# A change to a kernel

A Trainium2 kernel in Tile. Each change is traced through the code before it is run; then its result is given, and at the end why.

## The inputs

From the reference program:

~~~python
D_MODEL = 1024
BATCH = 1
SEQ = 512
DEPTH = 1
CHUNK = 64
MAX_STREAM_CHUNKS = 64
POOL_WINDOWS = (2, 4, 8, 16)
POOL_GROUPS = len(POOL_WINDOWS)
D_POOL = D_MODEL // 2
POOL_GW = D_POOL // POOL_GROUPS
D_CONV = D_MODEL // 2
CONV_WIDTH = 31
N_HEADS = 8
QK_NOPE = 64
QK_ROPE = 32
V_HEAD = 64
Q_LORA = 384
KV_LORA = 256
ROPE_THETA = 10000.0
Q_BLOCK = 128
N_BRANCH = 3
OFF_CONV = D_POOL
OFF_Q = OFF_CONV + 2 * D_CONV
OFF_KV = OFF_Q + Q_LORA
OFF_KR = OFF_KV + KV_LORA
OFF_GATE = OFF_KR + QK_ROPE
D_IN = OFF_GATE + N_BRANCH * D_MODEL
IN_SPLITS = (OFF_CONV, OFF_Q, OFF_KV, OFF_KR, OFF_GATE)
N_EXPERTS = 16
N_GROUPS = 4
EXPERTS_PER_GROUP = N_EXPERTS // N_GROUPS
TOPK_GROUPS = 1
TOP_K = 2
D_EXPERT = 512
MOE_BLOCK = 128
D_PLE = 256
DEEPNORM_ALPHA = (2 * DEPTH) ** 0.25
DEEPNORM_BETA = (8 * DEPTH) ** -0.25
LN_EPS = 1e-5
RMS_EPS = 1e-6
DEPTH_2 = 2
N_EVEN = (DEPTH_2 + 1) // 2
N_ODD = DEPTH_2 // 2
ALPHA = (2 * DEPTH_2) ** 0.25
BETA = (8 * DEPTH_2) ** -0.25
def setup_inputs(seed=0):
    out = dict(first_inputs(seed))
    for name, value in second_inputs(seed + 1).items():
        if name != "x":
            out[name + "_2"] = value
    return out
def setup_inputs(seed=0):
    import zlib
    import numpy as np
    out = dict(_drawn_inputs(seed))
    spreads = {}
    factors = {'conv_ln_b': 3.173,
     'q_norm_g': 5.097,
     'kv_norm_g': 4.255,
     'ssm_conv_b_2': 8.0,
     'ssm_d_2': 3.714,
     'ssm_norm_g_2': 8.0,
     'ffn_conv_b_2': 8.0}
    for name, (base, spread) in spreads.items():
        noise = np.random.default_rng([zlib.crc32(name.encode()), seed]).standard_normal(out[name].shape)
        drawn = base * np.exp(spread * noise) if base else spread * noise
        out[name] = jnp.asarray(drawn.astype(out[name].dtype))
    for name, factor in factors.items():
        out[name] = (out[name] * factor).astype(out[name].dtype)
    return out
~~~

## The kernel

This version passes the check below. Parts that the changes do not touch are left out, as marked.

~~~python
import heapq
from collections import deque
from contextlib import ExitStack
from itertools import chain, islice
import concourse.bass as bass
import concourse.tile as tile
from concourse import mybir
F32 = mybir.dt.float32
F32R = mybir.dt.float32r
BF16 = mybir.dt.bfloat16
I32 = mybir.dt.int32
AF = mybir.ActivationFunctionType
# ... lines 13 to 17 left out
S = 512
D = 1024
NT = S // P
# ... lines 21 to 38 left out
def drain(gen):
    for _ in gen:
        pass
class Prog:
    def __init__(self, ctx, tc, a, out):
# ... lines 44 to 55 left out
        self.put_off, self.busy, self.order = [], False, 0
# ... lines 57 to 67 left out
    def after(self, us, fn, key=None):
        heapq.heappush(self.put_off, (self.clock + us, self.order, fn, key))
        self.order += 1
    def step(self):
        _, _, fn, key = heapq.heappop(self.put_off)
# ... lines 73 to 76 left out
    def tick(self, us):
        self.clock += us
        if not self.busy:
            while self.spread and self.clock >= self.spread_at:
                self.spread_at = max(self.spread_at, self.clock - 2.0) + self.spread_gap
                self.spread.popleft()()
            while self.put_off and self.put_off[0][0] <= self.clock:
                self.step()
    def flush(self, key=None):
        while self.put_off and (key is None or any(p[3] == key for p in self.put_off)):
            self.step()
    def weave(self, main, fill, ratio):
        credit, t = 0.0, self.clock
        for _ in main:
            credit += (self.clock - t) * ratio
            while credit > 0.0:
# ... lines 93 to 97 left out
    def new_x(self):
        self.x = [self.f4(F32R, name="x") for _ in range(4)]
# ... lines 100 to 148 left out
    def split(self, hi, lo, src, scale=None):
# ... lines 150 to 182 left out
    def ahead(self, gen, n):
        q = deque()
        for x in gen:
            q.append(x)
            if len(q) > n:
                yield q.popleft()
        while q:
            yield q.popleft()
    def primed(self, gen, n):
# ... lines 192 to 195 left out
        yield from gen
# ... lines 197 to 222 left out
    def a_first(self, wts):
        ps = [self.psum() for _ in wts]
# ... lines 225 to 242 left out
    def b_tiles(self, w, col, n=512):
        ps = [self.psum()[:, :n] for _ in range(NT)]
# ... lines 245 to 250 left out
        for tt in range(NT):
# ... lines 252 to 289 left out
    def finish(self, w, korder, lhs, h, alpha, gb, post, scales=None):
# ... lines 291 to 293 left out
        st = [self.small([P, 2, 6], "fst", bufs=5) for _ in range(NT)]
# ... lines 295 to 298 left out
        for half in range(2):
            ko = korder[half]
            first, last = ko[0], ko[-1] + 1
            ps = [self.psum() for _ in range(NT)]
            n = len(ko) - (4 if half else 1)
            for _ in range(n):
# ... lines 305 to 308 left out
            ks = [x for _ in range(len(ko) - n) for x in next(seq)]
# ... lines 310 to 323 left out
    def ffn(self, l, h, post):
# ... lines 325 to 328 left out
        with self.tc.tile_pool(name=f"ffn{l}", bufs=1) as fp:
# ... lines 330 to 347 left out
            for i in range(NF):
                if i == 0:
                    first = deque(self.a_first([next(seq) for _ in range(4)]))
# ... lines 351 to 357 left out
                hid.append((hh, hl))
# ... lines 359 to 375 left out
    def thin(self, sp, w, then):
# ... lines 377 to 383 left out
        for k in range(KD):
            for i, x in enumerate(self.xk(k)):
# ... lines 386 to 397 left out
    def ssm(self, h, post):
# ... lines 399 to 402 left out
        with self.tc.tile_pool(name="ssm", bufs=1) as sp:
# ... lines 404 to 406 left out
            def steps(raw):
# ... lines 408 to 424 left out
                self.after(11.0, lambda: sums(dA.rearrange("p t h -> p (t h)")))
            def sums(dA):
# ... lines 427 to 447 left out
            xsf = [self.f4p.tile([P, 2, SSM_W], F32, name="xs", tag="f4") for _ in range(2)]
# ... lines 449 to 461 left out
            first = self.a_first([next(seq) for _ in range(4)])
# ... lines 463 to 541 left out
            ya = [self.f4(F32R, name="ya") for _ in range(4)]
            def shortconv():
                seq = self.a_seq([(w, o + i * P, KD, 1) for i in range(8) for o in (1024, 2048, 0)])
                for i in range(8):
                    ps = yield from self.a_gen(next(seq), self.xk, KD)
                    ch = T([P, S], "tmp", bufs=4)
                    nc.scalar.copy(ch, ps)
                    ps = yield from self.a_gen(next(seq), self.xk, KD)
# ... lines 550 to 552 left out
                    for tap, sh in ((1, 1), (0, 2)):
                        nc.vector.scalar_tensor_tensor(cc[:, sh:], ch[:, :S - sh], self.cv("scw", tap * 8 + i), cc[:, sh:],
                                                       op0=OP.mult, op1=OP.add)
                    ps = yield from self.a_gen(next(seq), self.xk, KD)
                    nc.vector.tensor_tensor(cc, cc, ps, op=OP.mult)
                    self.split(ya[i // 4][:, i % 4, :], ya[2 + i // 4][:, i % 4, :], cc)
            fill = shortconv()
            for _ in range(14):
                next(fill)
            self.flush()
            self.weave(scan(), fill, 3.2)
            drain(fill)
            def gated(tt, half, ps):
                th = T([P, S], "tmp", bufs=4)
                nc.scalar.activation(th, ps, AF.Tanh, scale=0.5)
                nc.vector.scalar_tensor_tensor(th, th, 1.0, ps, op0=OP.add, op1=OP.mult)
                xg = xs(tt)[:, half * 512:(half + 1) * 512]
                nc.vector.tensor_tensor(xg, xg, th, op=OP.mult)
                ssq = self.small([P, 1], "ssq")
                nc.scalar.activation(th, xg, AF.Square, scale=0.5, accum_out=ssq)
                nc.vector.tensor_scalar(ssq, ssq, 1.0 / 512.0, None, op0=OP.mult)
                rs = self.small([P, 1], "zrs")
                self.rsqrt(rs, ssq, LN_EPS)
                nc.vector.tensor_scalar(xg, xg, rs, 0.5, op0=OP.mult, op1=OP.mult)
            for tt, ps in enumerate(self.b_tiles(w, 3072)):
                gated(tt, 0, ps)
            for tt, ps in self.b_rows(w, 3072 + 512):
                gated(tt, 1, ps)
                self.after(6.0, lambda tt=tt: self.to_xT(xs(tt), tt))
            gb = self.ln_rows(a["ln_mix_g_2"][0], a["ln_mix_b_2"][0], sp, "bc")
            lhs = lambda k, sl: (ya[k // 4][:, k % 4, sl], ya[2 + k // 4][:, k % 4, sl]) if k < 8 else \
                self.xs(k - 8, sl)
            sc = lambda k: None if k < 8 else [self.cv("sng", k - 8 + q) for q in range(2)]
            k0, k1 = list(range(0, 8, 2)), list(range(8, 16, 2))
            fin = self.finish(wo, [k0 + k1, k1 + k0], lhs, h, ALPHA_2, gb, post, sc)
            for _ in range(16):
                next(fin)
            self.flush()
            drain(fin)
    def rope_tables(self, sp):
        nc = self.nc
        v = nc.vector
        tmp = sp.tile([P, S], F32, name="z", tag="z", bufs=2)
        pi = tmp[:, 192:192 + NT].bitcast(I32)
        nc.sync.dma_start(pi, self.a["positions"].rearrange("b (t p) -> p (b t)", p=P))
        pf = tmp[:, 200:200 + NT]
        v.tensor_copy(pf, pi)
        fr = tmp[:, 208:224]
        for j in range(16):
            nc.gpsimd.memset(fr[:, j:j + 1], ROPE_THETA ** (-2.0 * j / 32))
        SH = [P, NT, 16]
        ang, n, r = (tmp[:, i * 64:(i + 1) * 64].rearrange("p (t j) -> p t j", j=16) for i in range(3))
        v.tensor_tensor(ang, pf[:, :, None].to_broadcast(SH), fr[:, None, :].to_broadcast(SH), op=OP.mult)
        v.tensor_scalar(n, ang, 1.0 / TWO_PI, MAGIC, op0=OP.mult, op1=OP.add)
        v.tensor_scalar(n, n, MAGIC, None, op0=OP.subtract)
        v.scalar_tensor_tensor(r, n, -TP1, ang, op0=OP.mult, op1=OP.add)
        v.scalar_tensor_tensor(r, n, -TP2, r, op0=OP.mult, op1=OP.add)
        v.scalar_tensor_tensor(r, n, -TP3, r, op0=OP.mult, op1=OP.add)
        def wrap(x):
            v.tensor_scalar(n, x, PI_LO, -TWO_PI, op0=OP.is_gt, op1=OP.mult)
            v.tensor_tensor(x, x, n, op=OP.add)
            v.tensor_scalar(n, x, -PI_LO, TWO_PI, op0=OP.is_lt, op1=OP.mult)
            v.tensor_tensor(x, x, n, op=OP.add)
            v.tensor_scalar(x, x, PI_LO, -PI_LO, op0=OP.min, op1=OP.max)
        cs = sp.tile([P, NT, 2, 16], F32, name="cs")
        sn = sp.tile([P, NT, 2, 16], F32, name="sn")
        wrap(r)
        nc.scalar.activation(sn[:, :, 1, :], r, AF.Sin)
        v.tensor_scalar(sn[:, :, 0, :], sn[:, :, 1, :], -1.0, None, op0=OP.mult)
        v.tensor_scalar(r, r, TWO_PI / 4, None, op0=OP.add)
        wrap(r)
        nc.scalar.activation(cs[:, :, 0, :], r, AF.Sin)
        v.tensor_copy(cs[:, :, 1, :], cs[:, :, 0, :])
        return cs, sn
    def rope(self, sp, out, x, cs, sn, n):
        v = self.nc.vector
        xv = x.rearrange("p h (s j) -> p h s j", j=16)
        t = out.rearrange("p h (s j) -> p h s j", j=16)
        u = sp.tile([P, 4, 2, 16], F32, name="rpu", tag="rpu", bufs=1)[:, :n]
        v.tensor_tensor(t, xv, cs[:, None, :, :].to_broadcast([P, n, 2, 16]), op=OP.mult)
# ... lines 633 to 641 stand in the diff
            ps = self.psum()[:8, :P]
            self.tr(ps, sm, self.ident)
            r = sp.tile([P, S], F32, name="rsum", tag="rsum", bufs=1)
            t = r[0:8, 0:P]
            nc.scalar.copy(t, ps)
            d = self.dram.tile([2, S], F32, name=f"rows{self.pairs}")
            self.pairs += 1
            nc.gpsimd.dma_start(d.rearrange("j (t q) -> (j t) q", q=P), t)
            for j in range(2):
                nc.gpsimd.dma_start(r[j * 64:(j + 1) * 64, :], d[j:j + 1, :].to_broadcast([64, S]))
            return lambda: scale(pr, r)
        for i in range(n + 2):
# ... lines 654 to 660 stand in the diff
                nc.vector.tensor_reduce(mx, sc[:, :nk], axis=AX.X, op=OP.max, negate=True)
# ... lines 662 to 681 stand in the diff
    def mixer(self, x, h, post):
        nc, a, tc = self.nc, self.a, self.tc
        v = nc.vector
        w = a["w_in"][0]
        hd = self.dram.tile([S, D], F32, name="hin")
        with tc.tile_pool(name="mix", bufs=1) as sp:
            T = lambda shape, name, dt=F32, bufs=1: sp.tile(shape, dt, name=name, tag=name, bufs=bufs)
            tmp = lambda dt=F32: T([P, S], "tmp", dt, bufs=5)
            h0 = self.new_h()
            gb = self.f4p.tile([P, 2, D], F32, name="gb", tag="f4")
            for tt in range(NT):
                nc.sync.dma_start(h0[tt], x[tt * P:(tt + 1) * P, :])
                if tt < 2:
                    self.row(gb[:, tt, :], a[("ln_in_g", "ln_in_b")[tt]], D)
            for tt in range(NT):
                st = self.small([P, 2, 6], "fst", bufs=5)
                for q in range(2):
                    v.bn_stats(st[:, q, :], h0[tt][:, q * 512:(q + 1) * 512])
                self.ln_apply(h0[tt], st, gb)
                self.after(0.0, lambda tt=tt: self.to_xT(h0[tt], tt), ("x", tt))
            cqh, cql, ckv = self.f4(F32R, "cqh"), self.f4(F32R, "cql"), self.f4(F32R, "ckv")
            kr = T([P, NT, 32], "kr")
            def latent(ps, n, scale, hi, lo, tt, wait):
                t, u = tmp(), tmp()
                sq = self.small([P, 1], "lsq")
                nc.scalar.activation(t[:, :n], ps[:, :n], AF.Square, accum_out=sq)
                rs = self.small([P, 1], "lrs")
                v.tensor_scalar(sq, sq, 1.0 / n, None, op0=OP.mult)
                self.rsqrt(rs, sq, RMS_EPS)
                if scale != 1.0:
                    v.tensor_scalar(rs, rs, scale, None, op0=OP.mult)
                nc.scalar.activation(u[:, :n], ps[:, :n], AF.Copy, scale=rs)
                def turn():
                    pt = self.psum().rearrange("p (k c) -> p k c", c=P)
                    m = n // P
                    for k in range(m):
                        self.tr(pt[:, k, :], u[:, k * P:(k + 1) * P], self.ident)
                    sl = slice(tt * P, (tt + 1) * P)
                    self.split(hi[:, :m, sl], lo[:, :m, sl], pt[:, :m, :])
                self.after(wait, turn)
            for tt, ps in self.b_rows(w, 1536, 384):
                if tt == 0:
                    params = self.param_loads()
                latent(ps, 384, 96.0 ** -0.5, cqh, cql, tt, 5.0)
            for tt in range(NT):
                nc.sync.dma_start(hd[tt * P:(tt + 1) * P, :], h0[tt])
            self.param_columns(params)
            cs, sn = self.rope_tables(sp)
            for tt, ps in enumerate(self.b_tiles(w, 1920, 288)):
                self.rope(sp, kr[:, tt:tt + 1, :], ps[:, 256:288].rearrange("p (h j) -> p h j", h=1),
                          cs[:, tt], sn[:, tt], 1)
                latent(ps, 256, 1.0, ckv[:, 0:2], ckv[:, 2:4], tt, 4.0 + 2.5 * tt)
            self.ye = self.dram.tile([2 * S + CAP, D], F32, name="ye")
            z = tmp()
            nc.gpsimd.memset(z, 0.0)
            for half in range(2):
                nc.sync.dma_start(self.ye[:2 * S, half * 512:(half + 1) * 512].rearrange("(a p) c -> p a c", p=P),
                                  z[:, None, :].to_broadcast([P, 2 * NT, 512]))
            oa = self.f4(F32, "oa")
            def heads_weights(g):
                wq = self.b_chunk(a["w_uq"][0], 0, g * 384, [self.cv("qng", k) for k in range(2)], n=384)
                wq += self.b_chunk(a["w_uq"][0], 2, g * 384, [self.cv("qng", 2)], n=384, kt=1)
                return wq, self.b_chunk(a["w_ukv"][0], 0, g * 512, [self.cv("kng", k) for k in range(2)])
            def project(wq, wk):
                qT, kT = T([P, 4, S], "qT"), T([P, 4, S], "kT")
                vt = T([P, NT, 2, 256], "vt", F32R)
                def turn(src, dst, sl):
                    pt = self.psum().rearrange("p (k c) -> p k c", c=P)
                    for j in range(4):
                        self.tr(pt[:96, j, :], src[:, j, :], self.ident)
                    nc.scalar.copy(dst[:96, :, sl], pt[:96])
                for tt in range(NT):
                    sl = slice(tt * P, (tt + 1) * P)
                    pq, pk = self.psum()[:, :384], self.psum()
                    for k, wh, wl in wq:
                        self.mm3(pq, cqh[:, k, sl], cql[:, k, sl], wh, wl, k == 0, k == 2)
                    for k, wh, wl in wk:
                        self.mm3(pk, ckv[:, k, sl], ckv[:, 2 + k, sl], wh, wl, k == 0, k == 1)
                    pq = pq.rearrange("p (h j) -> p h j", j=96)
                    pk = pk.rearrange("p (h j) -> p h j", j=128)
                    qt, kt = T([P, 4, 96], "qt", bufs=2), T([P, 4, 96], "kt", bufs=2)
                    nc.scalar.copy(qt[:, :, 0:64], pq[:, :, 0:64])
                    self.rope(sp, qt[:, :, 64:96], pq[:, :, 64:96], cs[:, tt], sn[:, tt], 4)
                    nc.scalar.copy(kt[:, :, 0:64], pk[:, :, 0:64])
                    nc.gpsimd.tensor_copy(kt[:, :, 64:96], kr[:, tt:tt + 1, :].to_broadcast([P, 4, 32]))
                    y, x = vt[:, tt], pk.rearrange("p (n j) c -> p n j c", j=2)[:, :, :, 64:128]
                    nc.scalar.copy(y[:, :, 64:192].rearrange("p n (j c) -> p n j c", c=64), x)
                    for j in range(2):
                        v.tensor_tensor(y[:, :, 192 * j:192 * j + 64], x[:, :, j, :],
                                        y[:, :, 64 + 64 * j:128 + 64 * j].bitcast(F32), op=OP.subtract)
                    self.after(2.0, lambda qt=qt, sl=sl: turn(qt, qT, sl))
                    self.after(2.0, lambda kt=kt, sl=sl: turn(kt, kT, sl))
                return qT, kT, vt
            def heads(g, qT, kT, vt):
                def scores(j, tt):
                    nk = (tt + 1) * P
                    sc = self.psum()
                    self.mm(sc[:, :nk], qT[:96, j, tt * P:(tt + 1) * P], kT[:96, j, :nk], start=True, stop=False)
                    self.mm(sc[:, nk - P:nk], self.identb, self.chunkm, start=False, stop=True)
                    return sc
                def keys_down(pt, tt):
                    n, d = min(tt + 1, 2), 256 if tt == NT - 1 else 0
                    c = tt * P - d
                    self.split(*(t[:, c:c + 384 * n].rearrange("p (k c) -> p k c", c=384)[:, :, d:d + P] for t in pa),
                               pt[:, :n, :])
                    if tt >= 2:
                        c = (tt - 2) * P
                        self.split(*(pb[:, o + c:o + c + (tt - 1) * P].rearrange("p (k c) -> p k c", c=P) for o in (0, 512)),
                                   pt[:, 2:tt + 1, :])
# ... lines 791 to 798 stand in the diff
                    o = oa[j * 64:(j + 1) * 64, 2 * g + n, :]
                    nc.scalar.copy(o, po[(1 - j) * 64:(2 - j) * 64, :])
                    v.tensor_tensor(o, o, po[j * 64:(j + 1) * 64, :], op=OP.add)
# ... lines 802 to 808 stand in the diff
            am = lambda m: acc[m // 2][:, m % 2, :]
            conv = []
            self.spread_gap = 2.2
            def gate(b, m, wt, out):
                ps = yield from self.a_gen(wt, self.xk, KD)
                nc.scalar.activation(out, ps, AF.Tanh, scale=0.5, bias=self.bg[:, b * 8 + m:b * 8 + m + 1])
            def branch(b, xh, xl, proj, ms=range(8)):
                seq = self.a_seq([it for m in ms for it in [(w, 2208 + b * D + m * P, KD, 1), (proj, m * P, 4, 1)]])
                for m in ms:
                    t = tmp()
                    yield from gate(b, m, next(seq), t)
                    ps = yield from self.a_gen(next(seq), lambda k: (xh[:, k, :], xl[:, k, :]), 4)
                    if b == 0:
                        v.scalar_tensor_tensor(am(m), t, 1.0, ps, op0=OP.add, op1=OP.mult)
                    else:
                        v.scalar_tensor_tensor(t, t, 1.0, ps, op0=OP.add, op1=OP.mult)
                        nc.gpsimd.tensor_tensor(am(m), am(m), t, op=OP.add)
                    yield
            def channels(c):
                seq = self.a_seq([(w, o + c * P, KD, 1) for o in (512, 1024)])
                pa = yield from self.a_gen(next(seq), self.xk, KD)
                pg = yield from self.a_gen(next(seq), self.xk, KD)
                z = T([P, S], "z", bufs=2)
                nc.scalar.activation(z, pg, AF.Tanh, scale=0.5)
                v.scalar_tensor_tensor(z, z, 1.0, pa, op0=OP.add, op1=OP.mult)
                ca = T([P, S], "cacc", bufs=4)
                nc.scalar.activation(ca, z, AF.Copy, scale=self.cv("cw", 30 * 4 + c))
                conv.append(ca)
                def tap(k):
                    sh = 30 - k
                    return lambda: v.scalar_tensor_tensor(ca[:, sh:], z[:, :S - sh], self.cv("cw", k * 4 + c), ca[:, sh:],
                                                          op0=OP.mult, op1=OP.add)
                self.spread.extend(tap(k) for k in range(29, -1, -1))
                self.spread.append(lambda: nc.scalar.activation(ca, ca, AF.Identity, scale=0.5, bias=self.cv("cb", c)))
            def pooled(g, seq, pwh, pwl, poh, pol):
                pu = yield from self.a_gen(next(seq), self.xk, KD)
                u = tmp()
                nc.scalar.copy(u, pu)
                cur = u
                for st in range(g + 1):
                    sh = 1 << st
                    nx = tmp()
                    nc.gpsimd.tensor_copy(nx[:, :sh], cur[:, :sh])
                    nc.gpsimd.tensor_tensor(nx[:, sh:], cur[:, sh:], cur[:, :S - sh], op=OP.add)
                    cur = nx
                win = 2 << g
                e = self.small([P, 16], "pe")
                v.tensor_tensor(e[:, :win], cur[:, :win], self.inv16[:, :win], op=OP.mult)
                v.tensor_tensor(e[:, :win], e[:, :win], u[:, :win], op=OP.subtract)
                v.scalar_tensor_tensor(u, cur, 1.0 / win, u, op0=OP.mult, op1=OP.subtract)
                v.tensor_copy(u[:, :win], e[:, :win])
                uh, ul = tmp(F32R), tmp(F32R)
                self.split(uh, ul, u)
                def project():
                    ps = self.psum()
                    self.mm3(ps, pwh[:, g, :], pwl[:, g, :], uh, ul, True, True)
                    self.split(poh[:, g, :], pol[:, g, :], ps, scale=self.cv("psc", g))
                self.after(5.0 + 2.0 * g, project, "pool")
            def pools():
                pwh, pwl = self.wsplit(self.raw(a["pool_w"][0].rearrange("g c d -> (g c) d"), 4, P))
                seq = self.a_seq([(w, 0, KD, 4)], 1)
                for g in range(4):
                    yield from pooled(g, seq, pwh, pwl, poh, pol)
            first = channels(0)
            next(first)
            weights = [heads_weights(0)]
            drain(first)
            self.flush()
            poh, pol = self.f4(F32R, "poh"), self.f4(F32R, "pol")
            def more():
                weights.append(heads_weights(1))
                yield
            fills = [chain(channels(1), pools(), more()),
                     chain(channels(2), channels(3), branch(0, poh, pol, a["pool_proj"][0], range(2)))]
            for g in range(2):
                qkv = project(*weights[g])
                self.flush("pool")
                self.weave(heads(g, *qkv), fills[g], 1.9)
                drain(fills[g])
            acc += [self.hp.tile([P, 2, S], F32, name="macc", tag="h") for _ in range(3)]
# ... lines 889 to 905 left out
            def turn_back(t, sl):
                if not pn:
                    pn.extend(self.psum() for _ in range(4))
# ... lines 909 to 918 left out
            while self.spread:
# ... lines 920 to 940 left out
            for tt in range(NT):
                nc.sync.dma_start(h[tt], hd[tt * P:(tt + 1) * P, :])
            ko = list(range(0, KD, 2))
            emb, at = self.embed(), len(ko) * NT
            for i, _ in enumerate(self.finish(a["w_out"][0], [ko, ko], self.xs, h, ALPHA_1, gb, post)):
                if i == NT or i >= at:
                    next(emb)
    def fox(self, h, post):
# ... lines 949 to 951 left out
        with self.tc.tile_pool(name="fox", bufs=1) as sp:
# ... lines 953 to 955 left out
            vs = [self.f4p.tile([P, 8, 256], F32R, name="v", tag="f4") for _ in range(NT)]
# ... lines 957 to 964 left out
            def steps(raw):
                x = T(HV, "fx")
                nc.vector.tensor_tensor(x, raw, self.rows16["bf"][:, None, :].to_broadcast(HV), op=OP.add)
                m = T(HV, "fm")
                nc.vector.scalar_tensor_tensor(m, x, -1.0, x, op0=OP.mult, op1=OP.min)
                e = T(HV, "fe")
                nc.scalar.activation(e, m, AF.Exp)
                self.log1p(sp, m, e, HV)
                lf = T(HV, "lf")
                nc.vector.scalar_tensor_tensor(lf, x, 0.0, m, op0=OP.min, op1=OP.subtract)
                self.after(7.0, lambda: sums(lf))
            def sums(lf):
                pc = self.psum()[:, :64].rearrange("p (t h) -> p t h", h=16)
                self.mm(pc, self.upper, lf, start=True, stop=False)
                for c in range(NT - 1):
                    self.mm(pc[:, c + 1:, :], self.ones, lf[:, c:c + 1, :].to_broadcast([P, NT - 1 - c, 16]),
                                     start=False, stop=c == NT - 2)
                hi = T(HV, "cumh", F32R)
                nc.scalar.copy(hi, pc)
                nc.vector.tensor_tensor(cum[:, :, 16:32], pc, hi.bitcast(F32), op=OP.subtract)
                nc.vector.tensor_copy(cum[:, :, 0:16], hi.bitcast(F32))
                self.after(1.5, turn_sums)
            def turn_sums():
                pr = self.psum()[:32, :]
                for c in range(NT):
                    self.tr(pr[:, c * P:(c + 1) * P], cum[:, c, :], self.ident)
                nc.scalar.copy(cp, pr)
                nc.scalar.mul(cn, pr, -1.0)
            fl = T(HV, "fl")
            for tt, ps in self.b_rows(w, 2048 + 768, 272):
                values(tt, 768, ps[:, :256])
                nc.vector.tensor_copy(fl[:, tt, :], ps[:, 256:])
            steps(fl)
            for c in (0, 384):
                for tt, ps in enumerate(self.b_tiles(w, 2048 + c, 384)):
                    values(tt, c, ps)
            self.flush()
            of = [self.f4(name="of") for _ in range(2)]
            seq = self.a_seq([(w, o + i * P, KD, 1) for i in range(8) for o in (0, 1024)])
            part = {(nm, i, j): (T([P, S], f"{nm}1{i}{j}", F32R), T([P, S], f"{nm}2{i}{j}", F32R))
                    for nm in "qk" for i in range(2) for j in range(2)}
            for i in range(2):
                for j in range(2):
                    nc.scalar.copy(part["q", i, j][1][64:96, :], cp)
                    nc.scalar.copy(part["k", i, j][1][96:, :], cn)
            made = [0, 0]
            def qk(n):
                for nm in "qk":
                    ps = yield from self.a_gen(next(seq), self.xk, KD)
                    while made[1] < 8 * (n - 1):
                        yield True
                    for j in range(2):
                        src = ps[j * 64:(j + 1) * 64, :]
                        t1, t2 = part[nm, n % 2, j]
                        hd = self.sel2[:, 2 * n + j:2 * n + j + 1].to_broadcast([32, S])
                        if nm == "q":
                            self.split(t1[0:64, :], t1[64:, :], src, scale=0.125)
                            nc.gpsimd.tensor_copy(t2[0:64, :], t1[0:64, :])
                            nc.gpsimd.tensor_copy(t2[96:, :], hd)
                        else:
                            self.split(t1[0:64, :], t2[0:64, :], src)
                            nc.gpsimd.tensor_copy(t1[64:, :], t1[0:64, :])
                            nc.gpsimd.tensor_copy(t2[64:96, :], hd)
                    made[0] = n if nm == "k" else n - 1
                    yield
            ph, pl = T([P, 1664], "ph", F32R), T([P, 1664], "pl", F32R)
            def block(t, tt):
                d = 256 if tt == NT - 1 else 0
                c = tt * P - d
                return t[:, c:c + 384 * (tt + 1)].rearrange("p (k c) -> p k c", c=384)[:, :, d:d + P]
            def scores(hd, tt):
                nk = (tt + 1) * P
                sc = self.psum()
                for i in range(2):
                    q, k = (part[nm, hd // 2 % 2, hd % 2][i] for nm in "qk")
                    self.mm(sc[:, :nk], q[:, tt * P:(tt + 1) * P], k[:, :nk], start=i == 0, stop=False)
                self.mm(sc[:, nk - P:nk], self.identb, self.causal, start=False, stop=True)
                return sc
            def keys_down(pt, tt):
                self.split(block(ph, tt), block(pl, tt), pt[:, :tt + 1, :])
# ... lines 1045 to 1052 stand in the diff
                nc.scalar.copy(o, po[(1 - j) * 64:(2 - j) * 64, :])
                nc.vector.tensor_tensor(o, o, po[j * 64:(j + 1) * 64, :], op=OP.add)
            def scale(n, r):
                o = of[n // 4][:, n % 4, :]
                nc.vector.tensor_tensor(o, o, r, op=OP.mult)
            def turn(i):
                self.split(*self.xk(i), of[i // 4][:, i % 4, :])
            def fill():
# ... lines 1061 to 1072 stand in the diff
            drain(qk(0))
            rest = fill()
# ... lines 1075 to 1081 stand in the diff
                    if next(rest, True):
                        break
            gb.append(self.ln_rows(a["ln_mix_g_2"][1], a["ln_mix_b_2"][1]))
            drain(rest)
            turn(7)
            drain(fin)
    def moe(self, h, post):
        nc, a, tc = self.nc, self.a, self.tc
        v = nc.vector
        up, down = a["exp_w_up"][0], a["exp_w_down"][0]
        h1 = self.dram.tile([S, D], F32, name="h1")
        ye = self.ye
        with tc.tile_pool(name="moe", bufs=1) as sp:
            T = lambda shape, name, dt=F32, bufs=1: sp.tile(shape, dt, name=name, tag=name, bufs=bufs)
            E = [P, NT, 16]
            G = [P, NT * 4, 4]
            bc = lambda t, n: t[:, :, None].to_broadcast([P, t.shape[1], n])
            strict = T([P, P], "strict")
            v.tensor_tensor(strict, self.upper, self.ident, op=OP.subtract)
            def count(shape, name, pattern, base=0, mult=0):
                t = T(shape, name)
                nc.gpsimd.iota(t, pattern=pattern, base=base, channel_multiplier=mult, allow_small_or_imprecise_dtypes=True)
                return t
            down16 = count([P, 16], "down16", [[-1, 16]], 16)
            io = count([P, 16], "io16", [[1, 16]])
            tok = count([P, NT], "tok", [[P, NT]], 0, 1)
            iop = count([P, P], "iop", [[1, P]])
            both, pos, aff = T(E, "both"), T(E, "pos"), T(E, "aff")
            tab = T([CAP, 16], "tab", I32)
            sw = T([CAP, 16], "sw")
            spare = count([P, 1], "spare", [[0, 1]], 2 * S, 1)
            spare1 = count([P, 1], "spare1", [[0, 1]], 2 * S + 1, 1)
            tok2 = [tok, count([P, NT], "tok2", [[P, NT]], S, 1)]
            to = T([CAP, 16], "to", I32)
            ni, ctli = T([P, 1], "ni", I32), T([P, NOV], "ctli", I32)
            oh, pj, rh = [], [], []
            wt, oslot, orows, tables = [], [], [], []
            ready = []
            def first_max(x, n, m, nm):
                mx, ix, oh = T([P, m], nm + "m"), T([P, m], nm + "i"), T([P, m, n], nm + "o")
                v.tensor_reduce(mx, x, axis=AX.X, op=OP.max)
                v.tensor_tensor(oh, x, bc(mx, n), op=OP.is_equal)
                v.tensor_tensor(oh, oh, down16[:, None, 16 - n:].to_broadcast([P, m, n]), op=OP.mult)
                v.tensor_reduce(ix, oh, axis=AX.X, op=OP.max)
                v.tensor_tensor(oh, down16[:, None, 16 - n:].to_broadcast([P, m, n]), bc(ix, n), op=OP.is_equal)
                return mx, oh
            def pick(nm, o, x):
                t, r = T(E, "pick"), T([P, NT], nm)
                v.tensor_tensor(t, o, x, op=OP.mult)
                v.tensor_reduce(r, t, axis=AX.X, op=OP.add)
                return r
            def choose(raw):
                nc.scalar.activation(aff, raw, AF.Tanh, scale=0.5)
                v.tensor_scalar(aff, aff, 0.5, 0.5, op0=OP.mult, op1=OP.add)
                sel = T(E, "sel")
                v.tensor_tensor(sel, aff, self.rows16["rb"][:, None, :].to_broadcast(E), op=OP.add)
                selg = sel.rearrange("p t (g j) -> p (t g) j", j=4)
                m1, o1 = first_max(selg, 4, 16, "fa")
                rest = T(G, "rest")
                v.scalar_tensor_tensor(rest, o1, NEG, selg, op0=OP.mult, op1=OP.add)
                m2, o2 = first_max(rest, 4, 16, "fb")
                v.tensor_tensor(m1, m1, m2, op=OP.add)
                _, og = first_max(m1.rearrange("p (t g) -> p t g", g=4), 4, NT, "fc")
                keep = og.rearrange("p t g -> p (t g)")
                for o in (o1, o2):
                    v.tensor_tensor(o, o, bc(keep, 4), op=OP.mult)
                    oh.append(o.rearrange("p (t g) j -> p t (g j)", g=4))
                v.tensor_tensor(both, oh[0], oh[1], op=OP.add)
                self.after(5.0, place, "place")
                wt.extend(pick(f"w{j}", oh[j], aff) for j in range(2))
                ws = T([P, NT], "ws")
                v.tensor_tensor(ws, wt[0], wt[1], op=OP.add)
                v.reciprocal(ws, ws)
                for j in range(2):
                    v.tensor_tensor(wt[j], wt[j], ws, op=OP.mult)
                    r = T([P, NT, 48], f"rh{j}")
                    v.tensor_tensor(r[:, :, 0:16], oh[j], tok[:, :, None].to_broadcast(E), op=OP.mult)
                    v.tensor_tensor(r[:, :, 16:32], oh[j], tok2[j][:, :, None].to_broadcast(E), op=OP.mult)
                    v.tensor_tensor(r[:, :, 32:48], oh[j], wt[j][:, :, None].to_broadcast(E), op=OP.mult)
                    rh.append(r)
            def place():
# ... lines 1163 to 1185 left out
                for j in range(2):
                    for tt in range(NT):
                        lh = T([P, CAP], "tlh", bufs=8)
                        v.tensor_scalar(lh, iop[:, :CAP], pj[j][:, tt:tt + 1], None, op0=OP.is_equal)
                        lhs.append((lh, rh[j][:, tt, :]))
                self.after(3.0, lambda: tokens(lhs, free), "tokens")
                tables.append(lambda: slots(nov))
            def tokens(lhs, free):
                tp = self.psum()[:CAP, :48]
                for i, (lh, r) in enumerate(lhs):
# ... lines 1196 to 1201 left out
            def slots(nov):
# ... lines 1203 to 1220 left out
                for j in range(2):
# ... lines 1222 to 1229 left out
                    oslot.append(t)
# ... lines 1231 to 1234 left out
                    orows.append(r)
# ... lines 1236 to 1243 left out
            def fetch(n):
                chunks.extend(islice(load, n))
            def wrows():
                while chunks:
# ... lines 1248 to 1272 left out
            def product(x, n):
                ps = [self.psum() for _ in range(2)]
                for _ in range(n):
# ... lines 1276 to 1302 left out
            late = gb = None
            xs = dict(enumerate(ready))
            hid = None
            for e in range(NE + 1):
                if e < NE:
                    self.flush(("g", e))
                    th = glu(product(xs.pop(e), KD))
                    if e + 2 < NE:
                        xs[e + 2] = gather(e + 2)
                if e:
                    self.flush(("t", e - 1))
                    py = product(hid, 4)
                    if e == NE - 1:
                        late = self.ple_late_weights()
# ... lines 1317 to 1325 left out
            add = list(self.ple_late(sp, h, late))
            tags = ["xg", "xg", "yt", "yt", "xo"]
            y = []
            for i in range(2 * NT):
                r, tag = i % 2 * S + i // 2 * P, tags[i % 5]
                y.append(sp.tile([P, D], F32, name="yb", tag=tag, bufs=1 if tag == "xo" else 2))
# ... lines 1332 to 1343 left out
    def extra(self, T, h1, up, down, ni, tables, ctli, oslot, rows, iop, spare, glu):
# ... lines 1345 to 1347 left out
        def turned(x, dst, m):
            for j in range(0, m, 4):
                ps = self.psum().rearrange("p (k c) -> p k c", c=P)
                for i in range(4):
                    self.tr(ps[:, i, :CAP], x[:, (j + i) * P:(j + i + 1) * P], self.ident[:CAP, :CAP])
                v.tensor_copy(dst[:, j:j + 4, :], ps[:, :, :CAP])
        def product(w, ex, m, xt):
            ps = [self.psum() for _ in range(2)]
# ... lines 1356 to 1361 left out
        with tc.If(n > 0):
            tables()
            with tc.For_i(0, n):
# ... lines 1365 to 1384 left out
                turned(xg, xt, KD)
# ... lines 1386 to 1388 left out
                turned(th, ht, 4)
# ... lines 1390 to 1400 left out
    def embed(self):
# ... lines 1402 to 1416 left out
        self.pe = [self.f4(name="pe") for _ in range(2)]
        yield
        for tt in range(NT):
# ... lines 1420 to 1430 left out
        nc.scalar.activation(th, pg, AF.Tanh, scale=0.5)
# ... lines 1432 to 1434 left out
        for tt, pg in self.b_rows(self.a["ple_gate"][0], 0):
            self.ple_add(sp, self.pe[0][:, tt, :], pg, h[tt][:, :512])
            yield tt
    def ple_late_weights(self):
        hi, lo = ([self.f4(F32R, name=nm) for _ in range(2)] for nm in ("pgh", "pgl"))
# ... lines 1440 to 1445 left out
        for tt in range(NT):
# ... lines 1447 to 1449 left out
    def wsplit_scaled(self, v, scales):
# ... lines 1451 to 1456 left out
        for i, s in enumerate(scales):
# ... lines 1458 to 1462 left out
        nc.scalar.activation(t, ps, AF.Identity, scale=self.cv("xw", 36 + i), bias=self.cv("xb", i))
# ... lines 1464 to 1467 left out
        nc.scalar.activation(th, t, AF.Tanh, scale=0.5)
        nc.vector.scalar_tensor_tensor(t, th, 1.0, t, op0=OP.add, op1=OP.mult)
        return t
    def param_loads(self):
        a, nc = self.a, self.nc
        lst = [("cw", a["conv_dw"][0])]
        for key, nm in (("cb", "conv_b"), ("clg", "conv_ln_g"), ("clb", "conv_ln_b"), ("psc", "pool_scale"),
                        ("qng", "q_norm_g"), ("kng", "kv_norm_g"), ("bg", "b_gate"), ("scw", "sc_conv_w_2"),
                        ("xw", "ssm_conv_w_2"), ("xb", "ssm_conv_b_2"), ("sng", "ssm_norm_g_2")):
            lst.append((key, a[nm][0]))
# ... lines 1478 to 1481 left out
        for key, ap in lst:
# ... lines 1483 to 1486 left out
            while done < n:
                used = (pos + done) % P
                m = min(n - done, P - used)
                if used == 0:
                    i = len(parts)
                    parts.append(stage[:, i // 4, i % 4 * P:(i % 4 + 1) * P])
# ... lines 1493 to 1501 left out
        return pos, [(t, min(P, pos - i * P)) for i, t in enumerate(parts)]
# ... lines 1503 to 1510 left out
    def new_h(self):
        return [self.hp.tile([P, D], F32, name="h", tag="h") for _ in range(NT)]
def program(ctx, tc, a, out, phases=("mix", "moe", "ssm", "ffn0", "fox", "ffn1"), hin=None):
# ... lines 1514 to 1519 left out
        for tt in range(NT):
# ... lines 1521 to 1523 left out
    for i, ph in enumerate(phases):
# ... lines 1525 to 1528 left out
        if ph == "mix":
            k.mixer(a["x"][0], h, post)
        elif ph == "moe":
            k.moe(h, post)
        elif ph == "ssm":
            k.ssm(h, post)
        elif ph == "fox":
            k.fox(h, post)
        else:
            k.ffn(int(ph[3]), h, post)
# ... lines 1539 to 1545 left out
def kernel(**inputs):
# ... lines 1547 to 1549 left out
    from concourse.bass_utils import run_bass_kernel_spmd as _run
# ... lines 1551 to 1562 left out
~~~

## The check

Each version is built for the chip and then run in the instruction-level simulator with its race detector on. The run must end, and the outputs must be finite and agree with the reference within bounds. A version can fail by a data race, a semaphore race, a deadlock, NaN or inf, wrong values, a read of memory that it has not written, or a refusal by the build. The simulator fills memory that was never written with NaN and refuses most reads of bytes that still belong to an earlier tile. Tile gives a tile its slot at its first write; tiles of one tag take their slots in the order in which the code first writes them, while other ready work may be reordered; a deadlock over slots is found when the kernel is built. The race detector takes semaphore waits and drains, with what follows from them, as order. Queue order serves between TensorE's matmuls and transposes, except in the row-tile case below; on another engine it does not order a compute instruction's write after an earlier compute instruction's read, whatever the distance. It also counts as data races, when nothing orders them, two engines on one PSUM bank and 32-partition quadrant, reads included; two matmuls from different row tiles of one tiling mode into one bank and quadrant; and two Pool instructions in which different Q7 cores both read or both write the same 16 partitions, the cores being counted from each operand's start partition. A wait on an engine's compute instruction covers its earlier compute instructions. Most reads of SBUF or PSUM bytes last written under another tensor's name are refused, padding included.

## Change 1, to the kernel above

~~~diff
--- before.py
+++ after.py
@@ -633,9 +633,9 @@
         for s in range(2):
             v.tensor_tensor(u[:, :, s, :], xv[:, :, 1 - s, :], sn[:, None, s, :].to_broadcast([P, n, 16]), op=OP.mult)
         v.tensor_tensor(t, t, u, op=OP.add)
-    def attend(self, sp, heads, scores, keys_down, mix, scale):
+    def attend(self, sp, heads, order, scores, keys_down, mix, scale):
         nc = self.nc
-        units = [(hd, tt) for hd in heads for tt in range(NT)]
+        units = [(hd, tt) for hd in heads for tt in order]
         live, late, n = {}, deque(), len(units)
         def turned(pr, sm):
             nc.vector.reciprocal(sm, sm)
@@ -654,7 +654,7 @@
             if i < n:
                 hd, tt = units[i]
                 nk = (tt + 1) * P
-                if hd % 2 == 0 and tt == 0:
+                if i % 8 == 0:
                     sums = sp.tile([P, 8], F32, name="asum", tag="asum", bufs=2)
                 sc = scores(hd, tt)
                 mx = self.small([P, 1], "smx")
@@ -662,20 +662,21 @@
                 p = live[i] = sp.tile([P, S], F32, name="pr", tag="pr", bufs=2)
                 j = hd % 2 * NT + tt
                 nc.scalar.activation(p[:, :nk], sc[:, :nk], AF.Exp, bias=mx, accum_out=sums[:, j:j + 1])
-                if j == 7:
-                    live["s"] = hd // 2, sums
+                if i % 8 == 7:
+                    live["s"] = sums
             while late and late[0][0] <= i:
                 late.popleft()[1]()
-            if i >= 2 and units[i - 2][1] == NT - 1:
+            if i >= 2 and i % NT == 1:
                 mix(units[i - 2][0])
-                if units[i - 2][0] % 2:
-                    late.append((i + 4, turned(*live.pop("s"))))
             if 1 <= i < n + 1:
                 p, tt = live.pop(i - 1), units[i - 1][1]
                 pt = self.psum().rearrange("p (k q) -> p k q", q=P)
                 for k in range(tt + 1):
                     self.tr(pt[:, k, :], p[:, k * P:(k + 1) * P], self.ident)
                 keys_down(pt, tt)
+                hd = units[i - 1][0]
+                if i % 8 == 0:
+                    late.append((i + 7, turned(hd // 2, live.pop("s"))))
             yield
         for _, fn in late:
             fn()
@@ -791,8 +792,8 @@
                 def mix(j):
                     n, j = j // 2, j % 2
                     po = self.psum()
-                    for k in range(NT):
-                        for i in range(2):
+                    for i in range(2):
+                        for k in range(NT):
                             x = pa[i][:, 512 * k:384 * k + 512] if k < 2 else pb[:, 512 * i + 256 * (k - 2):][:, :512 - k * P]
                             self.mm(po[:, k * P:], vt[:, k, n, j * P:(j + 1) * P], x,
                                     start=k == 0 and i == 0, stop=k == NT - 1 and i == 1)
@@ -802,7 +803,7 @@
                 def scale(n, r):
                     o = oa[:, 2 * g + n, :]
                     v.tensor_tensor(o, o, r, op=OP.mult)
-                return self.attend(sp, range(4), scores, keys_down, mix, scale)
+                return self.attend(sp, range(4), range(NT), scores, keys_down, mix, scale)
             acc = [self.hp.tile([P, 2, S], F32, name="macc", tag="h")]
             pa = [self.hp.tile([P, D], F32R, name="pta", tag="h") for _ in range(2)]
             pb = self.hp.tile([P, D], F32R, name="ptb", tag="h")
@@ -1045,8 +1046,8 @@
             def mix(hd):
                 n, j = hd // 2, hd % 2
                 po = self.psum()
-                for k in range(NT):
-                    for x in (ph, pl):
+                for x in (ph, pl):
+                    for k in range(NT):
                         self.mm(po[:, k * P:], vs[k][:, n, j * P:(j + 1) * P], x[:, 512 * k:384 * k + 512],
                                 start=k == 0 and x is ph, stop=k == NT - 1 and x is pl)
                 o = of[n // 4][j * 64:(j + 1) * 64, n % 4, :]
@@ -1061,12 +1062,13 @@
                 for n in range(1, 8):
                     yield from qk(n)
                 for q in range(7):
-                    while made[1] < 8 * q + 14:
+                    while made[1] < 8 * q + 17:
                         yield True
                     turn(q)
                     yield
-                    if q % 2:
+                    if q in (1, 3):
                         yield from islice(fin, NT)
+                yield from islice(fin, NT)
             gb = []
             ko = list(range(0, KD, 2))
             fin = self.finish(wo, [ko, ko], self.xs, h, ALPHA_2, lambda: gb[0], post)
@@ -1075,7 +1077,7 @@
             for _ in range(6):
                 next(rest)
             due = self.clock
-            for i, _ in enumerate(self.attend(sp, range(16), scores, keys_down, mix, scale)):
+            for i, _ in enumerate(self.attend(sp, range(16), (3, 2, 1, 0), scores, keys_down, mix, scale)):
                 due = max(due + 2.15, self.clock)
                 made[1] = i + 1
                 while self.clock < due or made[0] < min(7, (i + 3) // 8):
~~~

### Trace

1. The hunks in order.
- `attend` takes a new `order`; `units` iterates over it.
- Inside the loop, `asum` tiles (two slots) are made at `i % 8 == 0`, and `live["s"]` becomes the bare tile at `i % 8 == 7`. The `mix` test becomes `i % NT == 1`. `turned` moves from after the odd head's `mix` to after `keys_down` at `i % 8 == 0`, with `late` delay 7. This touches tags `asum`, `rsum` (one slot), one PSUM tile and the DRAM rows.
- Mixer `mix`: the two loops swap, over one PSUM bank `po`.
- Mixer call passes `range(NT)`.
- Fox `mix`: the same swap.
- Fox `fill`: threshold 14 becomes 17; `fin` is advanced after q = 1, 3 and after the loop.
- Fox call passes `(3, 2, 1, 0)`.

2. Signature. The definition is `attend(self, sp, heads, order, scores, keys_down, mix, scale)`, and both printed callers pass six arguments in that order. `range(NT)` and the tuple can both be iterated again for every head, so `units` has 16 entries in the mixer and 64 in fox. No other call is visible; parts of other methods are left out.

3. Sums tile. Does each group of eight fill all eight columns of its own tile? In fox, units 0..7 are (0,3),(0,2),(0,1),(0,0),(1,3),(1,2),(1,1),(1,0). With `j = hd % 2 * NT + tt`, the columns are 3,2,1,0,7,6,5,4. The tile is made at i = 0 and stored at i = 7, after the last `accum_out`. The old test `tt == 0` would have made it too late under this order; the new one does not depend on order. A middle group, units 24..31, covers heads 6 and 7 alike, and the last, 56..63, heads 14 and 15. The transpose gives rows in (j t) order whatever the write order, so the layout `d.rearrange("j (t q) -> (j t) q", q=P)` is still right.

4. Is the tile that goes to `turned` the right one at i = 8? At that trip `sums` is first rebound to a new tile, which unit 8 writes. `live.pop("s")` still holds the tile stored at i = 7, and `hd = units[7][0]` is 1, so the pair is 0. At i = 16 the third tile needs the first slot, whose readers (the reciprocal and the transpose) were emitted at i = 8. At i = n the `if i < n` block is skipped, but `1 <= i < n + 1` holds, so the last pair is turned: i = 16 gives pair 1 in the mixer, i = 64 gives pair 7 in fox. At i = 0 the block is not entered.

5. `rsum` has one slot; can a new `r` be written before the old one's last reader exists in the code? `turned` at i = 8 queues its scale for 15. `while late and late[0][0] <= i` emits it at i = 15, and the next `turned` comes at i = 16. In fox the pattern repeats: 56, 63, 64. The final scale is queued for i = 71 and is emitted by `for _, fn in late: fn()` once the generator is exhausted. The mixer's second `heads` starts only after `weave` has consumed the first, whose tail has then run. The margin is one trip, and the order is fixed in the code, so no slot cycle forms.

6. Does scale now come before a head's product? Pair 0's odd head is head 1, whose last unit is 7. `i % NT == 1` gives i = 5 for `units[3]` (head 0) and i = 9 for `units[7]` (head 1). Scale is at 15, after both. i = 1 is excluded by `i >= 2`. The last mix is at i = 17 in the mixer and i = 65 in fox, both inside `range(n + 2)`, and the last scale follows the loop.

7. Are all four `keys_down` blocks ready at `mix`, and not overwritten? Unit 3's block is written at i = 4. At i = 5 `mix` is emitted before `keys_down` of unit 4, so head 0's blocks are read before head 1's first write is emitted, and Tile adds the wait. The last unit, 63, is written at i = 64 and mixed at 65. For fox, `block` puts query tile tt of key tile k at 128*tt + 384*k: k = 0 fills 0..512, k = 1 512..896, k = 2 1024..1280, k = 3 1536..1664. The `x` slices `512 * k:384 * k + 512` are exactly these, so reversed order leaves no unwritten column.

8. Probabilities under reversed order. `pr` has two slots; p(i) is read at trip i+1, before p(i+2) is written. A trip writes `p[:, :nk]` and transposes `range(tt + 1)` blocks, which is exactly nk columns. A short row after a long one therefore reads only its own bytes.

9. Accumulation in `po`. The first matmul is still k = 0 with `ph` (or i == 0), over all 512 columns with `start`. The Trainium skill's PSUM page says such a matmul clears the written bits of the bank's region and overwrites, and later ones add where the bit is set. After it all 512 columns are set; k = 1 ph adds to 128..512, k = 2 to 256..512, k = 3 to 384..512, then pl k = 0..3. No second `start` occurs, and `stop` falls on k = 3 with `pl`, the last issued. Each (k, x) pair occurs once, so only rounding order changes. In the mixer, k = 2, 3 read `pb` at 512*i and 512*i + 256 with widths 256 and 128, matching the writes at offsets 0 and 512.

10. Fox `turn(q)` reads `of` and overwrites `xk(q)`. Pair q's scale is emitted at trip 8q + 15, so `made[1]` must be at least 8q + 16; the threshold is 8q + 17. For q = 0 that is 17 against scale at trip 15; for q = 6 it is 65 against trip 63. The old 14 would now have read unscaled data, but it is gone. All `qk` generators finish before any turn, so the old x is no longer needed.

11. Can the fill spin for ever? `made[1]` reaches 66 on trip 65, and the largest threshold is 65, so `drain(rest)` ends. The `made[0]` test involves only `qk(n)`, whose threshold 8(n-1) is the number of units finished when pair n-2's parts were last used, in either order.

12. `fin` progress. Batch one uses k = 0 (x 0, 1) after q = 1; batch two k = 2 (x 2, 3) after q = 3; batch three k = 4 (x 4, 5), now after q = 6. The total stays 12 yields, matching `n = len(ko) - 1` = 3 times NT. `turn(7)` precedes `drain(fin)` for k = 6. The body of `finish` is partly left out, but its number of advances is the same, and `gb` is appended no later relative to its use.

13. PSUM slots. `turned` takes its tile after `keys_down` has read `pt`, and its copy follows at once; no new tile is held across trips. Operands and engines are those of the moved instructions, so legality is unchanged.

14. Weighing. The tightest new accesses are the `rsum` rewrite one trip after its scale, closed by `late[0][0] <= i` running ahead of the `turned` call, and `turn(q)` after scale, closed by `8 * q + 17`. Unseen lines of `finish` and the PSUM pool leave a small remainder. The forecast is that this version will pass.

Verdict before the run: it passes the check (chance of passing: 93 in 100).

### Result

The version passed the check.

## Why change 1 passed

A near version read memory that it had not written, or went out of bounds:

~~~text
RuntimeError: Attempt to read data for sbuf tensor qT_886 (id: 176) accessed memory that's uninitialized
~~~

From that version to this one:

~~~diff
--- before.py
+++ after.py
@@ -634,7 +634,7 @@
             v.tensor_tensor(u[:, :, s, :], xv[:, :, 1 - s, :], sn[:, None, s, :].to_broadcast([P, n, 16]), op=OP.mult)
         v.tensor_tensor(t, t, u, op=OP.add)
-    def attend(self, sp, heads, scores, keys_down, mix, scale):
+    def attend(self, sp, heads, order, scores, keys_down, mix, scale):
         nc = self.nc
-        units = [(hd, tt) for hd in heads for tt in reversed(range(NT))]
+        units = [(hd, tt) for hd in heads for tt in order]
         live, late, n = {}, deque(), len(units)
         def turned(pr, sm):
@@ -655,5 +655,5 @@
                 hd, tt = units[i]
                 nk = (tt + 1) * P
-                if hd % 2 == 0 and tt == NT - 1:
+                if i % 8 == 0:
                     sums = sp.tile([P, 8], F32, name="asum", tag="asum", bufs=2)
                 sc = scores(hd, tt)
@@ -663,9 +663,9 @@
                 j = hd % 2 * NT + tt
                 nc.scalar.activation(p[:, :nk], sc[:, :nk], AF.Exp, bias=mx, accum_out=sums[:, j:j + 1])
-                if j == NT:
+                if i % 8 == 7:
                     live["s"] = sums
             while late and late[0][0] <= i:
                 late.popleft()[1]()
-            if i >= 2 and units[i - 2][1] == 0:
+            if i >= 2 and i % NT == 1:
                 mix(units[i - 2][0])
             if 1 <= i < n + 1:
@@ -676,5 +676,5 @@
                 keys_down(pt, tt)
                 hd = units[i - 1][0]
-                if hd % 2 and tt == 0:
+                if i % 8 == 0:
                     late.append((i + 7, turned(hd // 2, live.pop("s"))))
             yield
@@ -804,5 +804,5 @@
                     o = oa[:, 2 * g + n, :]
                     v.tensor_tensor(o, o, r, op=OP.mult)
-                return self.attend(sp, range(4), scores, keys_down, mix, scale)
+                return self.attend(sp, range(4), range(NT), scores, keys_down, mix, scale)
             acc = [self.hp.tile([P, 2, S], F32, name="macc", tag="h")]
             pa = [self.hp.tile([P, D], F32R, name="pta", tag="h") for _ in range(2)]
@@ -1078,5 +1078,5 @@
                 next(rest)
             due = self.clock
-            for i, _ in enumerate(self.attend(sp, range(16), scores, keys_down, mix, scale)):
+            for i, _ in enumerate(self.attend(sp, range(16), (3, 2, 1, 0), scores, keys_down, mix, scale)):
                 due = max(due + 2.15, self.clock)
                 made[1] = i + 1
~~~

The place most easily broken is the mixer's query order. `project` does not write `qT` and `kT` at once: each of its four rounds queues `self.after(2.0, lambda qt=qt, sl=sl: turn(qt, qT, sl))`, and `tick` issues a queued turn only when the clock reaches it. The `self.flush("pool")` that follows does not force turns when no "pool" entry waits.

`scores` reads `qT[:96, j, tt * P:(tt + 1) * P]` and `kT[:96, j, :nk]`. With `range(NT)` the first unit needs only columns 0 to 128, from the oldest turn. Tile 3, from the newest turn, is needed only at unit 3.

The near version used `reversed(range(NT))` for every caller, so its first mixer unit asked for `qT` columns 384 to 512 and all 512 of `kT`. The message names `qT_886` as uninitialized; the slice is likely the one of tile 3, whose turn had not yet been issued. A read issued before its write has nothing to wait for. The rule comes from the code and the message.

Fox can run `(3, 2, 1, 0)` because `drain(qk(0))` writes full-width parts before `attend`, and `made[0]` holds later pairs back.

On a chip. No chip run of this version is shown, and a pass in the simulator leaves that open.

The trace in hindsight. The forecast was right, but no step asked whether `qT` and `kT` are written before the order that reads them; step 2 only accepts that `range(NT)` is passed. Step 2 is also false in a count: "both printed callers pass six arguments" should be seven (`sp`, heads, order, `scores`, `keys_down`, `mix`, `scale`). The other numbers recount: scale at trip 15 against the next `turned` at 16, `mix` at 5 and 9, 66 trips against a threshold of 65, 12 advances of `fin`. Steps 5, 6 and 10 close the moved scale soundly. Step 12 rests on left-out lines of `finish`, and step 13 on the unseen PSUM pool; the pass settles both for the simulator.

To carry over. When a change reorders the units of a shared loop, check for each caller that the operands of the new first unit have already been issued, above all where their writes are put off with `after`.
